# RMS sum-of-squares reductions moved from fp32 matmuls to split fp32r matmuls, with the operands laid over existing buffers

A Trainium2 kernel in raw Bass, reviewed for correctness before it was run.

## The reference

~~~python
import math
import jax, jax.numpy as jnp
from jax import lax
import numpy as np
D_MODEL = 1024
BATCH = 1
SEQ = 512
DEPTH = 1
CHUNK = 64
MIX_WIDTH = D_MODEL
HG_WIDTH = MIX_WIDTH // 2
CONV_WIDTH = MIX_WIDTH - HG_WIDTH
HG_EXPAND = 128
HG_HEADS = HG_WIDTH // HG_EXPAND
HG_DK = HG_EXPAND
HG_DV = HG_WIDTH // HG_HEADS
CONV_K = 3
N_MEM = 256
XA_HEADS = 4
XA_HEAD_DIM = D_MODEL // XA_HEADS
D_FF = ((8 * D_MODEL // 3 + 255) // 256) * 256
IN_COLS = 4 * HG_WIDTH + 3 * CONV_WIDTH
EPS = 1e-6
kernel_name = "hymba_hgrn2_shortconv_macaron_block"
def rmsnorm(x, g):
    xf = x.astype(jnp.float32)
    y = xf * lax.rsqrt(jnp.mean(xf * xf, axis=-1, keepdims=True) + EPS)
    return (y * g.astype(jnp.float32)).astype(x.dtype)
def swiglu(h, w_gu, w_down):
    gate, up = jnp.split(h @ w_gu, 2, axis=-1)
    return (jax.nn.silu(gate) * up) @ w_down
def hgrn2_chunkwise(q, log_f, k, v):
    B, T, H, DK = q.shape
    DV = v.shape[-1]
    n = T // CHUNK
    def to_chunks(a):
        return a.astype(jnp.float32).reshape(B, n, CHUNK, H, a.shape[-1]).transpose(1, 0, 3, 2, 4)
    qc, lfc, kc, vc = to_chunks(q), to_chunks(log_f), to_chunks(k), to_chunks(v)
    causal = jnp.tril(jnp.ones((CHUNK, CHUNK), dtype=bool))
    def step(S, inp):
        qb, lfb, kb, vb = inp
        b = jnp.cumsum(lfb, axis=2)
        diff = b[:, :, :, None, :] - b[:, :, None, :, :]
        decay = jnp.exp(jnp.where(causal[None, None, :, :, None], diff, -jnp.inf))
        attn = jnp.einsum('bhtk,bhtsk,bhsk->bhts', qb, decay, kb)
        o = attn @ vb + jnp.einsum('bhtk,bhkv->bhtv', qb * jnp.exp(b), S)
        b_last = b[:, :, -1:, :]
        S_new = jnp.exp(b_last[:, :, 0, :])[..., None] * S + jnp.einsum(
            'bhsk,bhsv->bhkv', kb * jnp.exp(b_last - b), vb)
        return S_new, o
    S0 = jnp.zeros((B, H, DK, DV), jnp.float32)
    _, o = lax.scan(step, S0, (qc, lfc, kc, vc))
    return o.transpose(1, 0, 3, 2, 4).reshape(B, T, H, DV)
def causal_dwconv(u, w):
    C = u.shape[-1]
    return lax.conv_general_dilated(
        u, w.astype(u.dtype)[:, None, :], window_strides=(1,), padding=[(CONV_K - 1, 0)],
        dimension_numbers=('NWC', 'WIO', 'NWC'), feature_group_count=C)
def token_mixing(h, w_in, lb, hg_norm, conv_w, conv_norm, w_out):
    B, T, _ = h.shape
    p = h @ w_in
    q, fz, i, g, gb, gc, u = jnp.split(
        p, np.cumsum([HG_WIDTH] * 4 + [CONV_WIDTH] * 2).tolist(), axis=-1)
    lbf = lb.astype(jnp.float32)
    f = lbf + (1.0 - lbf) * jax.nn.sigmoid(fz.astype(jnp.float32))
    log_f = jnp.log(f)
    k = 1.0 - f
    shp = (B, T, HG_HEADS, HG_DK)
    o_hg = hgrn2_chunkwise(jax.nn.silu(q).reshape(shp), log_f.reshape(shp),
                           k.reshape(shp), i.reshape(B, T, HG_HEADS, HG_DV))
    o_hg = rmsnorm(o_hg.astype(h.dtype), hg_norm).reshape(B, T, HG_WIDTH) * jax.nn.silu(g)
    o_cv = rmsnorm(gb * causal_dwconv(gc * u, conv_w), conv_norm)
    return jnp.concatenate([o_hg, o_cv], axis=-1) @ w_out
def cross_attention(h, m, wq, wkv, wo):
    B, T, _ = h.shape
    M = m.shape[1]
    q = (h @ wq).reshape(B, T, XA_HEADS, XA_HEAD_DIM)
    k, v = jnp.split(m @ wkv, 2, axis=-1)
    k = k.reshape(B, M, XA_HEADS, XA_HEAD_DIM)
    v = v.reshape(B, M, XA_HEADS, XA_HEAD_DIM)
    s = jnp.einsum('bthd,bmhd->bhtm', q, k).astype(jnp.float32) * (1.0 / math.sqrt(XA_HEAD_DIM))
    pr = jax.nn.softmax(s, axis=-1).astype(v.dtype)
    o = jnp.einsum('bhtm,bmhd->bthd', pr, v).reshape(B, T, D_MODEL)
    return o @ wo
def setup_inputs(seed: int = 0) -> dict:
    key = jax.random.key(seed)
    ks = iter(jax.random.split(key, 32))
    def nrm(shape, scale):
        return jax.random.normal(next(ks), shape, jnp.float32) * scale
    def gain(shape):
        return 1.0 + nrm(shape, 0.02)
    L = DEPTH
    return {
        "x": nrm((BATCH, SEQ, D_MODEL), 1.0),
        "mem": nrm((BATCH, N_MEM, D_MODEL), 1.0),
        "ffn1_norm": gain((L, D_MODEL)),
        "ffn1_w_gu": nrm((L, D_MODEL, 2 * D_FF), D_MODEL ** -0.5),
        "ffn1_w_down": nrm((L, D_FF, D_MODEL), D_FF ** -0.5),
        "mix_norm": gain((L, D_MODEL)),
        "w_in": nrm((L, D_MODEL, IN_COLS), D_MODEL ** -0.5),
        "lb_logits": nrm((DEPTH + 1, HG_WIDTH), 0.5),
        "hg_norm": gain((L, HG_DV)),
        "conv_w": nrm((L, CONV_K, CONV_WIDTH), CONV_K ** -0.5),
        "conv_norm": gain((L, CONV_WIDTH)),
        "w_out": nrm((L, MIX_WIDTH, D_MODEL), MIX_WIDTH ** -0.5),
        "xa_norm": gain((L, D_MODEL)),
        "mem_norm": gain((L, D_MODEL)),
        "xa_wq": nrm((L, D_MODEL, D_MODEL), D_MODEL ** -0.5),
        "xa_wkv": nrm((L, D_MODEL, 2 * D_MODEL), D_MODEL ** -0.5),
        "xa_wo": nrm((L, D_MODEL, D_MODEL), D_MODEL ** -0.5),
        "ffn2_norm": gain((L, D_MODEL)),
        "ffn2_w_gu": nrm((L, D_MODEL, 2 * D_FF), D_MODEL ** -0.5),
        "ffn2_w_down": nrm((L, D_FF, D_MODEL), D_FF ** -0.5),
        "final_norm": gain((D_MODEL,)),
    }
def reference(x, mem, ffn1_norm, ffn1_w_gu, ffn1_w_down, mix_norm, w_in, lb_logits,
              hg_norm, conv_w, conv_norm, w_out, xa_norm, mem_norm, xa_wq, xa_wkv, xa_wo,
              ffn2_norm, ffn2_w_gu, ffn2_w_down, final_norm):
    lower_bounds = jnp.cumsum(jax.nn.softmax(lb_logits.astype(jnp.float32), axis=0), axis=0)
    for l in range(DEPTH):
        x = x + 0.5 * swiglu(rmsnorm(x, ffn1_norm[l]), ffn1_w_gu[l], ffn1_w_down[l])
        x = x + token_mixing(rmsnorm(x, mix_norm[l]), w_in[l], lower_bounds[l],
                             hg_norm[l], conv_w[l], conv_norm[l], w_out[l])
        x = x + cross_attention(rmsnorm(x, xa_norm[l]), rmsnorm(mem, mem_norm[l]),
                                xa_wq[l], xa_wkv[l], xa_wo[l])
        x = x + 0.5 * swiglu(rmsnorm(x, ffn2_norm[l]), ffn2_w_gu[l], ffn2_w_down[l])
    return rmsnorm(x, final_norm)
_drawn_inputs = setup_inputs
def setup_inputs(seed=0):
    import zlib
    import numpy as np
    out = dict(_drawn_inputs(seed))
    spreads = {}
    factors = {'ffn1_norm': 5.079,
     'lb_logits': 3.118,
     'hg_norm': 8.0,
     'conv_norm': 4.782,
     'xa_norm': 8.0,
     'mem_norm': 8.0,
     'ffn2_norm': 8.0,
     'final_norm': 2.952}
    for name, (base, spread) in spreads.items():
        noise = np.random.default_rng([zlib.crc32(name.encode()), seed]).standard_normal(out[name].shape)
        drawn = base * np.exp(spread * noise) if base else spread * noise
        out[name] = __import__('jax').numpy.asarray(drawn.astype(out[name].dtype))
    for name, factor in factors.items():
        out[name] = (out[name] * factor).astype(out[name].dtype)
    return out
~~~

## The kernel before

This version passed the check below.

Parts that the change does not touch are left out, as marked.

~~~python
import concourse.bass as bass
from concourse import mybir
from contextlib import ExitStack
D = 1024
T = 512
KC = D // 128
FF = 2816
FC = FF // 128
HEADS = 4
CC = 4
M = 256
XH = 4
CHUNK = 64
NCH = T // CHUNK
TT = T // 128
EPS = 1e-6
HALVES = [slice(0, T // 2), slice(T // 2, T)]
SLOTS = 4
UNIT = 1024
DOWN_SPLIT = [8, 8, 6]
LEVELS = [32, 16, 8, 4, 2, 1]
NL = len(LEVELS) + 1
MASK_COLS = 64 * len(LEVELS) + 128
U_FFN1 = 0
N_UP = 2 * FC
N_DOWN = KC * len(DOWN_SPLIT)
U_DOWN1 = U_FFN1 + N_UP
U_MIX = U_DOWN1 + N_DOWN
MIX_SLOTS = [("f", 0), ("q", 0), ("v", 0), ("v", 1), ("v", 2), ("v", 3),
# ... lines 30 to 32 left out
U_WOUT = U_MIX + len(MIX_SLOTS)
U_KT = U_WOUT + KC
XA_ORDER = [("q", 0), ("q", 1), ("vx", 0), ("S", 0), ("vx", 1), ("q", 2), ("T", 0), ("q", 3), ("O", 0),
            ("q", 4), ("S", 1), ("q", 5), ("q", 6), ("T", 1), ("S", 2), ("q", 7), ("O", 1), ("T", 2), ("S", 3), ("O", 2)]
XA_OWN = XA_ORDER.index(("T", 2))
XU = {}
# ... lines 39 to 43 left out
U_WO = _u
U_FFN2 = U_WO + KC
U_DOWN2 = U_FFN2 + N_UP
NU = U_DOWN2 + N_DOWN
PRE = 6
ST = 14
OLD = 4
P_UNIT = 2 * (PRE + ST)
Q = T // 2
NF = PRE + ST
TILES = 26 + NF
PARAMS = {}
# ... lines 56 to 60 left out
NPAR = _at
HEAD_START = [1, 7, 12, 17]
HEAD_STEPS = [("A", 0), ("L", 0), ("L", 1), ("L", 2), ("K", 0), ("Q", 0), ("S", 0), ("O", 0), ("N", 0)]
STEPS = [[(kind, h, a) for h in range(HEADS) for r, (kind, a) in enumerate(HEAD_STEPS)
# ... lines 65 to 67 left out
def block_kernel(nc, w_all, x_t, mem_t, params, consts_mask, ident_d, out):
# ... lines 69 to 71 left out
    ALU = mybir.AluOpType
    ACT = mybir.ActivationFunctionType
    AX = mybir.AxisListType
    MULT, ADD, SUB = ALU.mult, ALU.add, ALU.subtract
    ctx = ExitStack()
    with ctx:
        def sb(name, shape, dt=f32, where=ctx):
            return where.enter_context(nc.sbuf_tensor(name, shape, dt))
        def sem(name):
            return ctx.enter_context(nc.semaphore(name))
        raw = sb("raw", [128, SLOTS, UNIT])
        wh = sb("wh", [128, SLOTS, UNIT], f32r)
        wl = sb("wl", [128, SLOTS, UNIT], f32r)
        x = sb("x", [128, KC, T])
        xh = sb("xh", [128, KC, T], f32r)
        xl = sb("xl", [128, KC, T], f32r)
        rstd = sb("rstd", [128, T])
        acc = sb("acc", [128, T])
        sq = sb("sq", [128, 2, T])
        gbuf = sb("gbuf", [128, 2, T])
        ubuf = sb("ubuf", [128, 2, T])
        convV, lf = ubuf[:, 0, :], ubuf[:, 1, :]
        half_tanh = gbuf[:, 0, :]
        ones = sb("ones", [128, 128])
        ident = sb("ident", [128, 128])
        masks = sb("masks", [128, MASK_COLS], u8)
        par = sb("par", [128, NPAR])
        lbs = sb("lbs", [128, 8, HEADS])
        few = sb("few", [128, 2])
        eps, one = few[:, 0:1], few[:, 1:2]
        cols = sb("cols", [128, TT])
        ffn_mem = ExitStack()
        zf = sb("zf", [128, TILES * T], f32, ffn_mem)
        ffn_mem.close()
# ... lines 106 to 117 left out
        HID = 26
# ... lines 119 to 129 left out
        V = sb("V", [128, TT, 512], f32, mix_mem)
        b = sb("b", [128, T], f32, mix_mem)
        restart = sb("restart", [128, T], f32, mix_mem)
        X = sb("X", [128, 2, T], f32, mix_mem)
        attn = sb("attn", [128, TT, 128], f32, mix_mem)
        eb = sb("eb", [128, T], f32, mix_mem)
        kd = sb("kd", [128, T], f32, mix_mem)
        kdT = sb("kdT", [128, TT, 128], f32, mix_mem)
        S = sb("S", [128, NCH - 1, 128], f32, mix_mem)
        osq = sb("osq", [128, T], f32, mix_mem)
        onrm = sb("onrm", [128, T], f32, mix_mem)[:, :]
        convC = sb("convC", [128, T], f32, mix_mem)
        convU = sb("convU", [128, 2 + T], f32, mix_mem)
        convO = sb("convO", [128, CC, T], f32, mix_mem)
        mix_mem.close()
        xa_mem = ExitStack()
        kv_mem = ExitStack()
        memf = sb("memf", [128, KC, M], f32, kv_mem)
        mh = sb("mh", [128, KC, M], f32r, kv_mem)
        ml = sb("ml", [128, KC, M], f32r, kv_mem)
# ... lines 150 to 162 left out
        P = ubuf[:, :, :].rearrange("p a t -> p (a t)").rearrange("p (t m) -> p t m", m=M)
        xa_mem.close()
        bank = [ctx.enter_context(nc.psum_tensor(f"bank{i}", [128, 512], f32)) for i in range(4)]
        score_bank = [ctx.enter_context(nc.psum_tensor(f"score{i}", [128, 512], f32)) for i in range(2)]
        o_bank = ctx.enter_context(nc.psum_tensor("o_bank", [128, 512], f32))
        n_bank = ctx.enter_context(nc.psum_tensor("n_bank", [128, 512], f32))
# ... lines 169 to 236 left out
        q_hi = sem("q_hi")
        q_lo = sem("q_lo")
        xs_done = sem("xs_done")
        xmax_ready = sem("xmax_ready")
        p_exp = sem("p_exp")
        up_added = [sem(f"up_added{i}") for i in range(2)]
        a22_loaded = [sem(f"a22_loaded{i}") for i in range(2)]
        x_old = sem("x_old")
        xn_new = sem("xn_new")
        xn_hi = sem("xn_hi")
        xn_lo = sem("xn_lo")
        t_new = sem("t_new")
        t_hi = sem("t_hi")
        t_lo = sem("t_lo")
        r1_done = sem("r1_done")
        r3_done = sem("r3_done")
        r4_done = sem("r4_done")
        r5_done = sem("r5_done")
        r6_done = sem("r6_done")
# ... lines 256 to 273 left out
        DIFFS = len(LEVELS) + 1
        EXPS = DIFFS + 1
        FN = {s_: i for i, s_ in enumerate([s_ for s_ in MIX_SLOTS if s_[0] in "qfg"])}
        SN = {s_: i for i, s_ in enumerate([s_ for s_ in MIX_SLOTS if s_[0] in "qg"])}
        G_UP1 = 0
        G_DOWN1 = G_UP1 + N_UP
        G_MIX = G_DOWN1 + KC
# ... lines 281 to 290 left out
        G_V = SLOT_GROUP[MIX_SLOTS.index(("v", 0))]
        G_WOUT = g
        G_KT = G_WOUT + KC
# ... lines 294 to 298 left out
        G_WO = g
        G_UP2 = G_WO + KC
        G_DOWN2 = G_UP2 + N_UP
        X_GROUP = [None, G_DOWN1, G_WOUT, G_WO, G_DOWN2]
        Q_X0, Q_X1, Q_CONV, Q_X2, Q_X3, Q_X4 = 0, 8, 16, 20, 28, 36
        n_uses = ["ffn1", "mix", "mixcol"]
        for steps_ in STEPS:
            n_uses += [(kind, h) for kind, h, _ in steps_ if kind in ("Q", "S", "N")]
        n_uses += ["conv", "mem", "xa"]
        n_uses += [(kind, i) for kind, i in XA_ORDER + [("T", 3), ("O", 3)] if kind in ("T", "O")]
        n_uses += ["ffn2", "final"]
        N = {n: i for i, n in enumerate(n_uses)}
        roots = [n for n in n_uses if isinstance(n, str) or n[0] == "N"]
        R = {n: i for i, n in enumerate(roots)}
        def score_no(h, a):
            return NL * h + a
        block = ctx.enter_context(nc.Block())
        @block.sync
        def _(sp):
            for k in range(KC):
                sp.dma_start(x[:, k, :], x_t[k, :, :]).then_inc(x_loaded[k], 16)
                if k == 0:
# ... lines 321 to 387 left out
        def _(act):
            def hi(u):
                slot = u % SLOTS
                act.wait_ge(raw_loaded[slot], u // SLOTS * 16)
                act.wait_ge(unit_used, u + 1 - SLOTS)
                nc.scalar.activation(wh[:, slot, :], raw[:, slot, :], ACT.Copy).then_inc(hi_ready, 1)
            def ahead(u):
                if u + SLOTS < NU:
                    hi(u + SLOTS)
            def ahead_loop(first, i4, c):
# ... lines 398 to 400 left out
                act.wait_ge(unit_used, i4 + (u + 1 - SLOTS))
                nc.scalar.activation(wh[:, slot, :], raw[:, slot, :], ACT.Copy).then_inc(hi_ready, 1)
            def square(src, n):
                if n >= 2:
                    act.wait_ge(sq_added, n - 1)
                nc.scalar.activation(sq[:, n % 2, :], src, ACT.Square).then_inc(sq_ready, 1)
            def new_x(phase, m, qn, split=True, i=None):
                xs = x[:, m, :] if i is None else x[:, bass.ds(i * 4 + m, 1), :].rearrange("p a t -> p (a t)")
                if i is None:
                    act.wait_ge(group_read, X_GROUP[phase] + m + 5)
                if split:
# ... lines 412 to 414 left out
                    else:
                        dst = xh[:, bass.ds(i * 4 + m, 1), :].rearrange("p a t -> p (a t)")
                        gcol = par[:, bass.ds(i * 4 + (gain[name] + m), 1)]
                    nc.scalar.activation(dst, xs, ACT.Copy, scale=gcol).then_inc(x_hi, 1)
                if i is None and qn + m >= 2:
                    act.wait_ge(sq_added, qn + m - 1)
                nc.scalar.activation(sq[:, (qn + m) % 2, :], xs, ACT.Square).then_inc(sq_ready, 1)
            own = [0]
            def link(ins):
                own[0] += 1
                ins.then_inc(act_step, 1)
                act.wait_ge(act_step, own[0])
            def inverse_root(name, dst, src, width):
                if name not in ("ffn1", "mixcol"):
                    act.preload_act_table_set("natural_log_exp_and_others")
                act.wait_ge(n_done, N[name] + 1)
                link(nc.scalar.activation(dst, src, ACT.Ln, bias=eps, scale=1.0 / width))
                nc.scalar.activation(dst, dst, ACT.Exp, scale=-0.5).then_inc(rms_ready, 1)
            def ffn(norm, which):
                u0, g0, hb = (U_FFN1, G_UP1, 0) if which == 0 else (U_FFN2, G_UP2, FC)
                n0 = ST * which
                def silu(j):
                    act.wait_ge(group_read, g0 + 2 * j + 5)
# ... lines 438 to 443 left out
                def x_split(i):
# ... lines 445 to 447 left out
                    else:
                        act.wait_ge(unit_used, u0 + 2 * OLD)
                    nc.scalar.activation(xh[:, 2 * i:2 * i + 2, :], xn[:, 2 * i:2 * i + 2, :], ACT.Copy).then_inc(xn_hi, 1)
                def t_split(o):
                    act.wait_ge(t_new, 4 * which + o + 1)
                    nc.scalar.activation(t_h[o], t_f[o], ACT.Copy).then_inc(t_hi, 1)
                def a22_split(p, at, used):
                    act.wait_ge(a22_loaded[p], at)
                    act.wait_ge(unit_used, used)
                    nc.scalar.activation(a22_h[p], a22[p], ACT.Copy).then_inc(a22_hi, 1)
                def g2_split(u, at, used):
                    slot = u % SLOTS
                    act.wait_ge(up_added[slot // 2], at)
                    act.wait_ge(unit_used, used)
                    nc.scalar.activation(wh[:, slot, :], raw[:, slot, :], ACT.Copy).then_inc(hi_ready, 1)
                def pair(j, i=None):
                    p = j % 2
# ... lines 465 to 467 left out
                    act.wait_ge(unit_used, u + us)
                    nc.scalar.activation(sum_h, sums, ACT.Copy).then_inc(sums_hi, 1)
                    act.wait_ge(r1_done, n + 1)
                    nc.scalar.activation(p1[p], E_bank[p], ACT.Copy).then_inc(p1_kept, 1)
                    if i is None:
                        ahead(us - 2)
# ... lines 474 to 485 left out
                    act.wait_ge(r5_done, n + 1)
                    nc.scalar.activation(p5, c_bank[p], ACT.Copy).then_inc(p5_kept, 1)
                    act.wait_ge(r6_done, n + 1)
                    nc.scalar.activation(v2, E_bank[p], ACT.Copy).then_inc(v2_kept, 1)
                    act.wait_ge(gate_made, n + 1)
                    nc.scalar.activation(gbuf[:, p, :], gbuf[:, p, :], ACT.Silu).then_inc(silu_ready, 1)
                def hid_split(n):
                    if n == NF // 2 - 1:
                        act.wait_ge(group_read, g0 + P_UNIT + 4)
                    nc.scalar.activation(tiles(zr, 2 * n, 2), tiles(zf, HID + 2 * n, 2), ACT.Copy).then_inc(hid_hi, 2)
                def hid_last(j):
                    act.wait_ge(group_read, g0 + 2 * j + 2 + 4)
# ... lines 498 to 550 left out
                if which == 0:
                    with act.Fori(0, KC // 4) as i:
                        for m in range(4):
                            for c in range(nd):
                                if c == nd - 1:
                                    act.wait_ge(group_read, i * 4 + (X_GROUP[phase] + m + 5))
                                    act.wait_ge(sq_added, i * 4 + (qn + m - 1))
                                ahead_loop(ud, i * (4 * nd), m * nd + c)
                            new_x(phase, m, qn, True, i)
# ... lines 560 to 573 left out
            for k in range(KC):
# ... lines 575 to 582 left out
                act.wait_ge(x_loaded[k], 16)
                nc.scalar.activation(xh[:, k, :], x[:, k, :], ACT.Copy, scale=pcol("ffn1", k)).then_inc(x_hi, 1)
                if k > 0:
                    square(x[:, k - 1, :], Q_X0 + k - 1)
            square(x[:, KC - 1, :], Q_X0 + KC - 1)
            act.wait_ge(consts_ready, 3)
            act.wait_ge(lb_diff, 1)
            nc.scalar.activation(lbs[:, 1:3, :], lbs[:, 1:3, :], ACT.Exp).then_inc(lb_exp, 1)
# ... lines 591 to 595 left out
            def step(kind, h, a):
# ... lines 597 to 605 left out
                if kind == "L" and (h, a) != (0, 0):
                    decays(h, a)
                if kind == "K":
                    act.wait_ge(diff_ready, DIFFS * (h + 1))
                    nc.scalar.activation(kd[:, :], kd[:, :], ACT.Exp).then_inc(exp_ready, 1)
                    nc.scalar.activation(eb[:, :], b[:, :], ACT.Exp).then_inc(exp_ready, 1)
                if kind == "O":
                    act.wait_ge(o_done, h + 1)
                    nc.scalar.activation(osq[:, :], o_bank[:, :], ACT.Square).then_inc(osq_ready, 1)
                if kind == "N":
                    inverse_root(("N", h), osq[:, :], n_bank[:, :], 128)
                    act.wait_ge(cat_new, h + 1)
                    nc.scalar.activation(cat_h[:, h, :], onrm, ACT.Copy).then_inc(cat_hi, 1)
            for at, (kind, c) in enumerate(MIX_SLOTS):
                if at == 0:
                    inverse_root("mix", rstd[:, :], n_bank[:, :], D)
                if at == 1:
                    inverse_root("mixcol", cols[:, :], n_bank[:, 0:TT], D)
                if kind in "qfg":
# ... lines 625 to 634 left out
                if at == len(MIX_SLOTS) - 2:
                    act.wait_ge(cat_lo, HEADS)
                    act.dma_start(memf[:, :, :], mem_t).then_inc(mem_loaded, 16)
                if kind == "B":
# ... lines 639 to 641 left out
            for c in range(CC):
                act.wait_ge(cat_new, HEADS + c + 1)
                nc.scalar.activation(cat_h[:, HEADS + c, :], convO[:, c, :], ACT.Copy).then_inc(cat_hi, 1)
            act.wait_ge(mem_loaded, 16)
            for k in range(KC):
                if k >= 2:
                    act.wait_ge(msq_added, k)
                nc.scalar.activation(msq[:, k % 2, :], memf[:, k, :], ACT.Square).then_inc(msq_ready, 1)
            for m in range(KC):
                ahead(U_WOUT + m)
                if m == 1:
                    inverse_root("mem", rstd[:, 0:M], n_bank[:, 0:M], D)
                new_x(2, m, Q_X2)
                for k in range(2 * (m - 2), 2 * (m - 1)) if 2 <= m < 6 else ():
                    act.wait_ge(mem_norm, k + 1)
                    nc.scalar.activation(mh[:, k, :], memf[:, k, :], ACT.Copy).then_inc(mem_hi, 1)
            for g in range(KC):
                ahead(U_KT + g)
                if g == 3:
                    inverse_root("xa", rstd[:, :], n_bank[:, :], D)
                act.wait_ge(unit_used, U_KT + g + 1)
                nc.scalar.activation(kTh[:, g, :], bank[(G_KT + g) % 4][:, 0:M], ACT.Copy).then_inc(kv_hi, 1)
            for kind, i in XA_ORDER + [("T", 3), ("O", 3)]:
                if kind == "q":
                    act.wait_ge(group_read, XG["q", i] + 5)
                    nc.scalar.activation(qhl[:, (i // 2) % 2, 0, i % 2, :], gbuf[:, i % 2, :], ACT.Copy)\
                        .then_inc(q_hi, 1)
                    ahead(XU["q", i])
                if kind == "vx":
# ... lines 671 to 673 left out
                    for t in range(2):
                        nc.scalar.activation(vxh[:, t, 512 * i:512 * i + 512], bank[(XG["vx", i] + t) % 4][:, :],
                                             ACT.Copy).then_inc(kv_hi, 1)
                if kind == "S":
                    act.wait_ge(xmax_ready, i + 1)
                    if i > 0:
                        act.wait_ge(n_done, N["T", i - 1] + 1)
                    for t in range(TT):
                        nc.scalar.activation(P[:, t, :], score_bank[t // 2][:, (t % 2) * M:(t % 2 + 1) * M], ACT.Exp,
                                             bias=smax[:, t:t + 1], scale=1.0 / 16, accum_out=ssum[:, t:t + 1])\
                            .then_inc(p_exp, 1)
                if kind == "T":
                    act.wait_ge(n_done, N["T", i] + 1)
                    for t, bk in enumerate((o_bank, n_bank)):
                        nc.scalar.activation(pTh[:, t, :], bk[:, :], ACT.Copy).then_inc(pt_hi, 1)
                if kind == "O":
                    act.wait_ge(n_done, N["O", i] + 1)
                    for d, bk in enumerate((o_bank, n_bank)):
                        nc.scalar.activation(cat_h[:, 2 * i + d, :], bk[:, :], ACT.Copy).then_inc(cat_hi, 1)
            for m in range(KC):
                ahead(U_WO + m)
                new_x(3, m, Q_X3)
            ffn("ffn2", 1)
            act.preload_act_table_set("natural_log_exp_and_others")
            act.wait_ge(sq_added, Q_X4 + KC - 2)
            for h, bk in enumerate((n_bank, o_bank)):
                act.wait_ge(x_half, h + 1)
                nc.scalar.activation(sq[:, 1, HALVES[h]], x[:, KC - 1, HALVES[h]], ACT.Square).then_inc(sq_half, 1)
                act.wait_ge(n_done, N["final"] + h + 1)
                link(nc.scalar.activation(rstd[:, HALVES[h]], bk[:, HALVES[h]], ACT.Ln, bias=eps, scale=1.0 / D))
                nc.scalar.activation(rstd[:, HALVES[h]], rstd[:, HALVES[h]], ACT.Exp, scale=-0.5).then_inc(rms_ready, 1)
        @block.vector
        def _(dve):
            steps = [0]
            def link(ins):
                steps[0] += 1
                ins.then_inc(dve_step, 1)
                dve.wait_ge(dve_step, steps[0])
                return ins
            V_ = nc.vector
            V_.memset(ones[:, :], 1.0).then_inc(consts_ready, 1)
            V_.memset(one, 1.0).then_inc(consts_ready, 1)
            V_.memset(eps, EPS).then_inc(consts_ready, 1)
            link(V_.memset(acc[:, :], 0.0))
            V_.memset(rstd[:, :], 0.0).then_inc(group_read, 4)
            V_.memset(cols[:, :], 0.0).then_inc(c21_read, 2)
            dve.wait_ge(piece_loaded[0], 16)
            V_.tensor_copy(wh[:, :, 0:128], raw[:, :, 0:128]).then_inc(first_hi, 1)
            dve.wait_ge(par_loaded, 16)
            l0 = par[:, PARAMS["lb"]:PARAMS["lb"] + HEADS]
            l1 = par[:, PARAMS["lb"] + HEADS:PARAMS["lb"] + 2 * HEADS]
            link(V_.tensor_tensor(lbs[:, 0, :], l0, l1, ALU.max))
            V_.tensor_tensor(lbs[:, 1, :], l0, lbs[:, 0, :], SUB)
            V_.tensor_tensor(lbs[:, 2, :], l1, lbs[:, 0, :], SUB).then_inc(lb_diff, 1)
            def chunk_lo(phase, m, qn, i=None, split=True):
                off = 0 if i is None else i * 4
                if split:
# ... lines 731 to 736 left out
                    dve.wait_ge(x_hi, off + (KC * phase + m + 1))
                    V_.scalar_tensor_tensor(out=dl, in0=xs, scalar=gcol, in1=dh.bitcast(f32), op0=MULT, op1=SUB)\
                        .then_inc(x_lo, 1)
                add_squares(qn + m, off)
            def add_squares(n, off=0):
                dve.wait_ge(sq_ready, off + (n + 1))
                if n > 0:
                    dve.wait_ge(sq_added, off + n)
                V_.tensor_tensor(acc[:, :], acc[:, :], sq[:, n % 2, :], ADD).then_inc(sq_added, 1)
            def norm_of(name):
                dve.wait_ge(rms_ready, R[name] + 1)
                if name not in ("ffn1", "ffn2", "mix"):
                    clear()
            cleared = [0]
            def clear():
                cleared[0] += 1
                V_.memset(acc[:, :], 0.0).then_inc(acc_clear, 1)
                dve.wait_ge(acc_clear, cleared[0])
            def update_x(m, g, u, scale, i=None, nd=1):
                off = 0 if i is None else i * 4
# ... lines 757 to 760 left out
            def ffn(norm, which):
# ... lines 762 to 783 left out
                def x_low(i):
                    dve.wait_ge(xn_hi, 4 * which + i + 1)
                    two = slice(2 * i, 2 * i + 2)
                    V_.tensor_tensor(xl[:, two, :], xn[:, two, :], xh[:, two, :].bitcast(f32), SUB).then_inc(xn_lo, 2)
                B11, B12, B21, B22 = xn[:, 0:4, 0:Q], xn[:, 0:4, Q:T], xn[:, 4:8, 0:Q], xn[:, 4:8, Q:T]
                def t_make(o):
# ... lines 790 to 801 left out
                def t_low(o):
                    dve.wait_ge(t_hi, 4 * which + o + 1)
                    V_.tensor_tensor(t_l[o], t_f[o], t_h[o].bitcast(f32), SUB).then_inc(t_lo, 1)
                def unit_low(u, off=None):
                    slot = u % SLOTS
                    dve.wait_ge(hi_ready, u + 1 if off is None else off + (u + 1))
                    V_.tensor_tensor(wl[:, slot, :], raw[:, slot, :], wh[:, slot, :].bitcast(f32), SUB).then_inc(lo_ready, 1)
                def sums_make(p, n, refill=True):
                    if refill:
                        dve.wait_ge(sums_lo, n)
# ... lines 812 to 1015 left out
            def step(kind, h, a):
# ... lines 1017 to 1043 left out
                if kind == "Q":
                    take_scores(h, 6)
                    dve.wait_ge(exp_ready, EXPS * (h + 1))
                    V_.tensor_tensor(qb[:, h % 2, :], qb[:, h % 2, :], eb[:, :], MULT).then_inc(qd_ready, 1)
                    dve.wait_ge(n_done, N["Q", h] + 1)
                    V_.tensor_copy(kdT[:, :, :], n_bank[:, :].rearrange("p (t k) -> p t k", t=TT))\
                        .then_inc(kdT_ready, 1)
                if kind == "S":
                    dve.wait_ge(n_done, N["S", h] + 1)
                    for c in range(NCH - 1):
                        u = (n_bank, o_bank)[c % 2][:, 128 * (c // 2):128 * (c // 2 + 1)]
                        if c == 0:
                            ins = V_.tensor_copy(S[:, 0, :], u)
                        else:
                            ins = V_.scalar_tensor_tensor(out=S[:, c, :], in0=S[:, c - 1, :],
                                                          scalar=eb[:, CHUNK * (c + 1) - 1:CHUNK * (c + 1)],
                                                          in1=u, op0=MULT, op1=ADD)
                        ins.then_inc(S_ready, 1)
                        dve.wait_ge(S_ready, (NCH - 1) * h + c + 1)
                if kind == "N":
                    dve.wait_ge(rms_ready, R["N", h] + 1)
                    V_.tensor_tensor(onrm, o_bank[:, :], osq[:, :], MULT).then_inc(o_read, 1)
                    dve.wait_ge(o_read, h + 1)
                    dve.wait_ge(silu_done, SN["g", h] + 1)
                    V_.scalar_tensor_tensor(out=onrm, in0=onrm, scalar=pcol("hgn", 0),
                                            in1=gb[:, h % 2, :], op0=MULT, op1=MULT).then_inc(cat_new, 1)
                    dve.wait_ge(cat_hi, h + 1)
                    V_.tensor_tensor(cat_l[:, h, :], onrm, cat_h[:, h, :].bitcast(f32), SUB)\
                        .then_inc(cat_lo, 1)
            for at, (kind, c) in enumerate(MIX_SLOTS):
                g = SLOT_GROUP[at]
# ... lines 1075 to 1122 left out
            for c in range(CC + 1):
                if c < CC:
                    V_.scalar_tensor_tensor(out=convO[:, c, :], in0=convO[:, c, :], scalar=pcol("convn", c),
                                            in1=osq[:, :], op0=MULT, op1=MULT).then_inc(cat_new, 1)
                if c > 0:
                    dve.wait_ge(cat_hi, HEADS + c)
                    V_.tensor_tensor(cat_l[:, HEADS + c - 1, :], convO[:, c - 1, :],
                                     cat_h[:, HEADS + c - 1, :].bitcast(f32), SUB).then_inc(cat_lo, 1)
            clear()
            V_.memset(rstd[:, M:2 * M], 0.0).then_inc(msq_added, 1)
# ... lines 1133 to 1136 left out
            for m in range(KC):
                update_x(m, G_WOUT, U_WOUT, 1.0)
                if m == 2:
                    dve.wait_ge(rms_ready, R["mem"] + 1)
                for k in range(2 * (m - 2), 2 * (m - 1)) if 2 <= m < 6 else ():
                    V_.scalar_tensor_tensor(out=memf[:, k, :], in0=memf[:, k, :], scalar=pcol("mem", k),
                                            in1=rstd[:, 0:M], op0=MULT, op1=MULT).then_inc(mem_norm, 1)
                chunk_lo(2, m, Q_X2)
                for k in range(2 * (m - 2), 2 * (m - 1)) if 2 <= m < 6 else ():
                    dve.wait_ge(mem_hi, k + 1)
                    V_.tensor_tensor(ml[:, k, :], memf[:, k, :], mh[:, k, :].bitcast(f32), SUB).then_inc(mem_lo, 1)
            for g in range(KC):
                dve.wait_ge(kv_hi, g + 1)
                V_.tensor_tensor(kTl[:, g, :], bank[(G_KT + g) % 4][:, 0:M], kTh[:, g, :].bitcast(f32), SUB)\
                    .then_inc(group_read, 1)
            norm_of("xa")
            for kind, i in XA_ORDER + [("T", 3), ("O", 3)]:
                if kind == "q":
                    g = XG["q", i]
                    dve.wait_ge(unit_used, XU["q", i] + 1)
                    V_.tensor_tensor(gbuf[:, i % 2, :], bank[g % 4][:, :], rstd[:, :], MULT).then_inc(group_read, 1)
                    dve.wait_ge(q_hi, i + 1)
                    slot = (i // 2) % 2
                    V_.tensor_tensor(qhl[:, slot, 1, i % 2, :], gbuf[:, i % 2, :], qhl[:, slot, 0, i % 2, :].bitcast(f32),
                                     SUB).then_inc(q_lo, 1)
                if kind == "vx":
                    for t in range(2):
                        cs = slice(512 * i, 512 * i + 512)
                        dve.wait_ge(kv_hi, KC + 2 * i + t + 1)
                        V_.tensor_tensor(vxl[:, t, cs], bank[(XG["vx", i] + t) % 4][:, :],
                                         vxh[:, t, cs].bitcast(f32), SUB).then_inc(group_read, 1)
                if kind == "S":
                    dve.wait_ge(xs_done, i + 1)
# ... lines 1170 to 1183 left out
                if kind == "O":
                    for d, bk in enumerate((o_bank, n_bank)):
                        dve.wait_ge(cat_hi, KC + 2 * i + d + 1)
                        V_.tensor_tensor(cat_l[:, 2 * i + d, :], bk[:, :], cat_h[:, 2 * i + d, :].bitcast(f32), SUB)\
                            .then_inc(cat_lo, 1)
            for m in range(KC):
                update_x(m, G_WO, U_WO, 1.0)
# ... lines 1191 to 1213 left out
        def _(pe):
# ... lines 1215 to 1220 left out
            def group(u, g, x_phase=None, src=(xh, xl), cols_=T, ready=None, release=None):
# ... lines 1222 to 1233 left out
                last.then_inc(unit_used, 1)
            def n_wait(name):
                if N[name] == 0:
                    return
# ... lines 1238 to 1240 left out
                elif prev[0] == "S":
                    pe.wait_ge(S_ready, (NCH - 1) * (prev[1] + 1))
                elif prev[0] == "T":
                    pe.wait_ge(pt_lo, 2 * prev[1] + 2)
                elif prev[0] == "O":
                    pe.wait_ge(cat_lo, KC + 2 * prev[1] + 2)
                else:
                    pe.wait_ge(rms_ready, R[prev] + 1)
            def sum_squares(name, added):
                pe.wait_ge(sq_added, added)
                n_wait(name)
                nc.tensor.matmul(n_bank[:, :], ones[:, :], acc[:, :], start=True, stop=True)\
                    .then_inc(n_done, 1)
            def ffn(which, norm, qn):
                u0, g0, hb = (U_FFN1, G_UP1, 0) if which == 0 else (U_FFN2, G_UP2, FC)
                ph = 0 if which == 0 else 3
                if which == 0:
                    pe.wait_ge(group_read, SLOTS)
                    for k in range(KC - 2):
# ... lines 1260 to 1394 left out
            def final_sum(h):
                if h == 0:
                    pe.wait_ge(sq_added, Q_X4 + KC - 1)
                    n_wait("final")
                bk = (n_bank, o_bank)[h][:, HALVES[h]]
                nc.tensor.matmul(bk, ones[:, :], acc[:, HALVES[h]], start=True, stop=False)
                pe.wait_ge(sq_half, h + 1)
                nc.tensor.matmul(bk, ones[:, :], sq[:, 1, HALVES[h]], start=False, stop=True).then_inc(n_done, 1)
            pe.wait_ge(consts_ready, 1)
            for _ in range(8):
                nc.tensor.matmul(n_bank[:, 0:128], ones[:, :], ones[:, :], start=True, stop=True)
            ffn(0, "ffn1", Q_X0)
            def step(kind, h, a):
# ... lines 1408 to 1426 left out
                if kind == "Q":
                    pe.wait_ge(kd_ready, h + 1)
                    if h == 0:
                        pe.wait_ge(ident_loaded, 16)
                    n_wait(("Q", h))
                    for t in range(TT):
                        ts = slice(128 * t, 128 * t + 128)
                        last = nc.tensor.transpose(n_bank[:, ts], kd[:, ts], ident[:, :])
                    last.then_inc(n_done, 1)
                if kind == "S":
                    pe.wait_ge(kdT_ready, h + 1)
                    pe.wait_ge(group_read, G_V + TT + 4)
                    n_wait(("S", h))
                    if h > 0:
                        pe.wait_ge(o_read, h)
                    for half, bk in enumerate((n_bank, o_bank)):
                        for c in range(half, NCH - 1, 2):
                            rows = slice(64 * half, 64 * half + 64)
                            last = nc.tensor.matmul(bk[:, 128 * (c // 2):128 * (c // 2 + 1)],
                                                    kdT[rows, c // 2, :], V[rows, c // 2, 128 * h:128 * h + 128],
                                                    start=True, stop=True)
                    last.then_inc(n_done, 1)
                if kind == "O":
                    pe.wait_ge(S_ready, (NCH - 1) * (h + 1))
# ... lines 1451 to 1453 left out
                        nc.tensor.matmul(o_bank[:, ts], V[:, t, 128 * h:128 * h + 128], attn[:, t, :],
                                         start=(t == 0), stop=False, skip_group_check=True)
                    pe.wait_ge(qd_ready, h + 1)
                    for c in range(1, NCH):
                        cs = slice(CHUNK * c, CHUNK * c + CHUNK)
                        last = nc.tensor.matmul(o_bank[:, cs], S[:, c - 1, :], qb[:, h % 2, cs],
                                                start=False, stop=(c == NCH - 1), skip_group_check=True)
                    last.then_inc(o_done, 1)
                if kind == "N":
                    pe.wait_ge(osq_ready, h + 1)
                    n_wait(("N", h))
                    nc.tensor.matmul(n_bank[:, :], ones[:, :], osq[:, :], start=True, stop=True).then_inc(n_done, 1)
            for at, (kind, c) in enumerate(MIX_SLOTS):
                u = U_MIX + at
                if kind == "v":
                    pe.wait_ge(lo_ready, u + 1)
                    for t in range(TT):
                        g = G_V + t
                        if c == 0:
                            pe.wait_ge(group_read, g + 1)
                        for kk in range(2):
# ... lines 1475 to 1483 left out
                if at == 1:
                    n_wait("mixcol")
                    for t in range(TT):
                        last = nc.tensor.matmul(n_bank[:, t:t + 1], acc[:, 128 * t:128 * t + 128], ones[:, 0:1],
                                                start=True, stop=True)
                    last.then_inc(n_done, 1)
                for st in STEPS[at]:
                    step(*st)
            def together(u0, g0, at_k, ready):
# ... lines 1493 to 1495 left out
                for k in range(KC - 3):
                    pe.wait_ge(cat_lo, ready + k + 1)
                    for c in range(4):
                        if k == 0:
# ... lines 1500 to 1502 left out
                    if k in at_k:
                        at_k[k]()
                pe.wait_ge(cat_lo, ready + KC)
                for c in range(4):
                    part(c, KC - 3)
                    part(c, KC - 2)
                    part(c, KC - 1).then_inc(unit_used, 1)
            def out_part(c, ks):
                for k in ks:
                    if c == 0:
                        pe.wait_ge(cat_lo, k + 1)
                    if k == 0:
                        pe.wait_ge(lo_ready, U_WOUT + c + 1)
# ... lines 1516 to 1530 left out
            pe.wait_ge(msq_added, KC + 1)
            n_wait("mem")
            nc.tensor.matmul(n_bank[:, 0:M], ones[:, :], rstd[:, M:2 * M], start=True, stop=True).then_inc(n_done, 1)
            for m in range(4, KC):
                group(U_WOUT + m, G_WOUT + m, src=(cat_h, cat_l))
# ... lines 1536 to 1637 left out
def kernel(**inputs):
# ... lines 1639 to 1653 left out
    args = [nc.dram_tensor(n, a.shape, mybir.dt.from_np(a.dtype), kind="ExternalInput").ap() for n, a in arrays.items()]
    out = nc.dram_tensor("out_t", (KC, 128, T), mybir.dt.float32, kind="ExternalOutput").ap()
# ... lines 1656 to 1660 left out
~~~

## The change

The cross-partition sums of squares for the mix, cross-attention and second FFN norms, and for the four HGRN head norms, were plain fp32 matmuls against a matrix of ones. Each summand is now split into a rounded fp32r high part, made on ScalarE, and an fp32r remainder, made on VectorE. TensorE accumulates two fp32r products against `ones_r`. To save SBUF, `sqr` takes over the storage of `sq`, and `osq_l` and `osq_h` take over `osq` and `onrm` at times when the old contents are dead.

~~~diff
--- before.py
+++ after.py
@@ -86,14 +86,18 @@
         xh = sb("xh", [128, KC, T], f32r)
         xl = sb("xl", [128, KC, T], f32r)
         rstd = sb("rstd", [128, T])
         acc = sb("acc", [128, T])
-        sq = sb("sq", [128, 2, T])
+        sq_mem = ExitStack()
+        sq = sb("sq", [128, 2, T], f32, sq_mem)
+        sq_mem.close()
+        sqr = sb("sqr", [128, 2, T], f32r)
         gbuf = sb("gbuf", [128, 2, T])
         ubuf = sb("ubuf", [128, 2, T])
         convV, lf = ubuf[:, 0, :], ubuf[:, 1, :]
         half_tanh = gbuf[:, 0, :]
         ones = sb("ones", [128, 128])
+        ones_r = sb("ones_r", [128, 128], f32r)
         ident = sb("ident", [128, 128])
         masks = sb("masks", [128, MASK_COLS], u8)
         par = sb("par", [128, NPAR])
         lbs = sb("lbs", [128, 8, HEADS])
@@ -135,10 +139,14 @@
         eb = sb("eb", [128, T], f32, mix_mem)
         kd = sb("kd", [128, T], f32, mix_mem)
         kdT = sb("kdT", [128, TT, 128], f32, mix_mem)
         S = sb("S", [128, NCH - 1, 128], f32, mix_mem)
-        osq = sb("osq", [128, T], f32, mix_mem)
-        onrm = sb("onrm", [128, T], f32, mix_mem)[:, :]
+        o_mem = ExitStack()
+        osq = sb("osq", [128, T], f32, o_mem)
+        onrm = sb("onrm", [128, T], f32, o_mem)[:, :]
+        o_mem.close()
+        osq_l = sb("osq_l", [128, T], f32r, mix_mem)
+        osq_h = sb("osq_h", [128, T], f32r, mix_mem)
         convC = sb("convC", [128, T], f32, mix_mem)
         convU = sb("convU", [128, 2 + T], f32, mix_mem)
         convO = sb("convO", [128, CC, T], f32, mix_mem)
         mix_mem.close()
@@ -242,8 +250,13 @@
         up_added = [sem(f"up_added{i}") for i in range(2)]
         a22_loaded = [sem(f"a22_loaded{i}") for i in range(2)]
         x_old = sem("x_old")
         xn_new = sem("xn_new")
+        acc_hi = sem("acc_hi")
+        acc_lo = sem("acc_lo")
+        osq_hi = sem("osq_hi")
+        osq_lo = sem("osq_lo")
+        ones_ready = sem("ones_ready")
         xn_hi = sem("xn_hi")
         xn_lo = sem("xn_lo")
         t_new = sem("t_new")
         t_hi = sem("t_hi")
@@ -307,8 +320,9 @@
         n_uses += ["conv", "mem", "xa"]
         n_uses += [(kind, i) for kind, i in XA_ORDER + [("T", 3), ("O", 3)] if kind in ("T", "O")]
         n_uses += ["ffn2", "final"]
         N = {n: i for i, n in enumerate(n_uses)}
+        SPLIT = {"mix": 0, "xa": 1, "ffn2": 2}
         roots = [n for n in n_uses if isinstance(n, str) or n[0] == "N"]
         R = {n: i for i, n in enumerate(roots)}
         def score_no(h, a):
             return NL * h + a
@@ -423,9 +437,14 @@
             def link(ins):
                 own[0] += 1
                 ins.then_inc(act_step, 1)
                 act.wait_ge(act_step, own[0])
+            def acc_split(name):
+                act.wait_ge(sq_added, {"mix": Q_X1, "xa": Q_X2, "ffn2": Q_X3}[name] + KC)
+                nc.scalar.activation(sqr[:, 0, :], acc[:, :], ACT.Copy).then_inc(acc_hi, 1)
             def inverse_root(name, dst, src, width):
+                if name in ("mix", "ffn2"):
+                    acc_split(name)
                 if name not in ("ffn1", "mixcol"):
                     act.preload_act_table_set("natural_log_exp_and_others")
                 act.wait_ge(n_done, N[name] + 1)
                 link(nc.scalar.activation(dst, src, ACT.Ln, bias=eps, scale=1.0 / width))
@@ -611,8 +630,12 @@
                     nc.scalar.activation(eb[:, :], b[:, :], ACT.Exp).then_inc(exp_ready, 1)
                 if kind == "O":
                     act.wait_ge(o_done, h + 1)
                     nc.scalar.activation(osq[:, :], o_bank[:, :], ACT.Square).then_inc(osq_ready, 1)
+                    act.wait_ge(osq_ready, h + 1)
+                    if h > 0:
+                        act.wait_ge(cat_lo, h)
+                    nc.scalar.activation(osq_h[:, :], osq[:, :], ACT.Copy).then_inc(osq_hi, 1)
                 if kind == "N":
                     inverse_root(("N", h), osq[:, :], n_bank[:, :], 128)
                     act.wait_ge(cat_new, h + 1)
                     nc.scalar.activation(cat_h[:, h, :], onrm, ACT.Copy).then_inc(cat_hi, 1)
@@ -654,8 +677,9 @@
                 new_x(2, m, Q_X2)
                 for k in range(2 * (m - 2), 2 * (m - 1)) if 2 <= m < 6 else ():
                     act.wait_ge(mem_norm, k + 1)
                     nc.scalar.activation(mh[:, k, :], memf[:, k, :], ACT.Copy).then_inc(mem_hi, 1)
+            acc_split("xa")
             for g in range(KC):
                 ahead(U_KT + g)
                 if g == 3:
                     inverse_root("xa", rstd[:, :], n_bank[:, :], D)
@@ -712,8 +736,10 @@
                 return ins
             V_ = nc.vector
             V_.memset(ones[:, :], 1.0).then_inc(consts_ready, 1)
             V_.memset(one, 1.0).then_inc(consts_ready, 1)
+            dve.wait_ge(consts_ready, 1)
+            V_.tensor_copy(ones_r[:, :], ones[:, :]).then_inc(ones_ready, 1)
             V_.memset(eps, EPS).then_inc(consts_ready, 1)
             link(V_.memset(acc[:, :], 0.0))
             V_.memset(rstd[:, :], 0.0).then_inc(group_read, 4)
             V_.memset(cols[:, :], 0.0).then_inc(c21_read, 2)
@@ -742,9 +768,14 @@
                 dve.wait_ge(sq_ready, off + (n + 1))
                 if n > 0:
                     dve.wait_ge(sq_added, off + n)
                 V_.tensor_tensor(acc[:, :], acc[:, :], sq[:, n % 2, :], ADD).then_inc(sq_added, 1)
+            def acc_low(name):
+                dve.wait_ge(acc_hi, SPLIT[name] + 1)
+                V_.tensor_tensor(sqr[:, 1, :], acc[:, :], sqr[:, 0, :].bitcast(f32), SUB).then_inc(acc_lo, 1)
             def norm_of(name):
+                if name in ("mix", "ffn2"):
+                    acc_low(name)
                 dve.wait_ge(rms_ready, R[name] + 1)
                 if name not in ("ffn1", "ffn2", "mix"):
                     clear()
             cleared = [0]
@@ -1060,8 +1091,10 @@
                                                           in1=u, op0=MULT, op1=ADD)
                         ins.then_inc(S_ready, 1)
                         dve.wait_ge(S_ready, (NCH - 1) * h + c + 1)
                 if kind == "N":
+                    dve.wait_ge(osq_hi, h + 1)
+                    V_.tensor_tensor(osq_l[:, :], osq[:, :], osq_h[:, :].bitcast(f32), SUB).then_inc(osq_lo, 1)
                     dve.wait_ge(rms_ready, R["N", h] + 1)
                     V_.tensor_tensor(onrm, o_bank[:, :], osq[:, :], MULT).then_inc(o_read, 1)
                     dve.wait_ge(o_read, h + 1)
                     dve.wait_ge(silu_done, SN["g", h] + 1)
@@ -1144,8 +1177,9 @@
                 chunk_lo(2, m, Q_X2)
                 for k in range(2 * (m - 2), 2 * (m - 1)) if 2 <= m < 6 else ():
                     dve.wait_ge(mem_hi, k + 1)
                     V_.tensor_tensor(ml[:, k, :], memf[:, k, :], mh[:, k, :].bitcast(f32), SUB).then_inc(mem_lo, 1)
+            acc_low("xa")
             for g in range(KC):
                 dve.wait_ge(kv_hi, g + 1)
                 V_.tensor_tensor(kTl[:, g, :], bank[(G_KT + g) % 4][:, 0:M], kTh[:, g, :].bitcast(f32), SUB)\
                     .then_inc(group_read, 1)
@@ -1246,8 +1280,15 @@
                     pe.wait_ge(cat_lo, KC + 2 * prev[1] + 2)
                 else:
                     pe.wait_ge(rms_ready, R[prev] + 1)
             def sum_squares(name, added):
+                if name in SPLIT:
+                    pe.wait_ge(acc_lo, SPLIT[name] + 1)
+                    n_wait(name)
+                    pe.wait_ge(ones_ready, 1)
+                    nc.tensor.matmul(n_bank[:, :], ones_r[:, :], sqr[:, 0, :], start=True, stop=False)
+                    nc.tensor.matmul(n_bank[:, :], ones_r[:, :], sqr[:, 1, :], start=False, stop=True).then_inc(n_done, 1)
+                    return
                 pe.wait_ge(sq_added, added)
                 n_wait(name)
                 nc.tensor.matmul(n_bank[:, :], ones[:, :], acc[:, :], start=True, stop=True)\
                     .then_inc(n_done, 1)
@@ -1459,11 +1500,13 @@
                         last = nc.tensor.matmul(o_bank[:, cs], S[:, c - 1, :], qb[:, h % 2, cs],
                                                 start=False, stop=(c == NCH - 1), skip_group_check=True)
                     last.then_inc(o_done, 1)
                 if kind == "N":
-                    pe.wait_ge(osq_ready, h + 1)
+                    pe.wait_ge(osq_lo, h + 1)
                     n_wait(("N", h))
-                    nc.tensor.matmul(n_bank[:, :], ones[:, :], osq[:, :], start=True, stop=True).then_inc(n_done, 1)
+                    pe.wait_ge(ones_ready, 1)
+                    nc.tensor.matmul(n_bank[:, :], ones_r[:, :], osq_h[:, :], start=True, stop=False)
+                    nc.tensor.matmul(n_bank[:, :], ones_r[:, :], osq_l[:, :], start=False, stop=True).then_inc(n_done, 1)
             for at, (kind, c) in enumerate(MIX_SLOTS):
                 u = U_MIX + at
                 if kind == "v":
                     pe.wait_ge(lo_ready, u + 1)
~~~

## The check

The check is the build for the chip, then a run in the instruction-level simulator with its race detector on. The run must end, and the outputs must be finite and agree with the reference within bounds. The ways it can end:

A. it passes
B. a data race: two accesses to the same memory (SBUF, PSUM or DRAM) that nothing orders, a PSUM bank conflict among them
C. a semaphore race: a wait that different increments can meet, or an increment or clear that is not ordered with a wait and can change what the wait sees
D. deadlock or hang: instructions wait on each other for ever, whether the build finds the cycle, the simulator stops, or the run times out
E. NaN or inf turns up in an output or on the way
F. wrong values: finite, but they differ from the reference by more than the check allows
G. a read of memory that was never written or still holds another tile's data, or an access out of bounds
H. the build refuses the kernel: no space, an operand or instruction that the hardware rules do not allow, or a check of the builder such as low-precision accumulation
I. the chip stops the program with an error

## The review, before the run

**Aliases.** `sq_mem.close()` comes before `sqr`, so `sqr` lies on `sq`. `o_mem` frees `osq` and `onrm`, then `osq_l` and `osq_h` are allocated in that order. So `osq_l` lies on `osq` and `osq_h` on `onrm`. This is the pattern already used for `zf`.

**`sqr[:, 0]`.** ACT writes it after `sq_added` reaches `Q_X1`, `Q_X2` or `Q_X3` plus `KC`, which is 16, 28 or 36. The adds are numbered 0–7, 8–15, 16–19 (conv), 20–27 and 28–35, so every square of that norm has been read by then.

**`sqr[:, 1]`.** DVE writes it after `acc_hi` 1, 2 or 3. Through ACT's wait this also follows DVE's own last read of `sq[:, 1]`.

**Reuse of `sq`.** PE reads both halves and only the second matmul increments `n_done`. ACT waits for that in `inverse_root` before the next square (conv, `new_x(3)`, X4). Safe.

**`acc`.** ACT's read is covered by `acc_hi`. DVE clears it only after `rms_ready`. For mix, `acc` survives until `mixcol` has used it. Safe.

**Head norm, trip by trip.**
- ACT squares into `osq` after `o_done`. PE's S step waits `o_read` ≥ h, so the old rstd in `osq` is already dead.
- The copy into `osq_h` waits for its own `osq_ready` and then for `cat_lo` ≥ h. By then heads 0..h-1 have finished with `onrm`: DVE's subtraction increments `cat_lo` and follows `cat_hi`.
- DVE subtracts in place, `osq_l` over `osq`, after `osq_hi`; input and output addresses match exactly.
- PE waits `osq_lo`. ACT's Ln overwrites `osq` only after `n_done`. DVE overwrites `onrm` only after `rms_ready`. Each step is ordered.
- The conv norm reuses `osq` after head 3, when ACT has already passed `n_done` and `cat_new`.

**Constants.** `ones_r` is copied after `consts_ready` ≥ 1, and the `ones` memset is the first increment. PE already uses the same wait. Both new matmul sites wait `ones_ready`.

**PSUM.** `start=True, stop=False` and then `start=False, stop=True` cover the same full bank, with nothing between them. `n_wait` still guards the earlier reader.

**Space and dtypes.** Only `ones_r` adds SBUF, 512 bytes per partition. The visible permanent buffers plus `zf` come to roughly 206 KB, so about 206.5 KB after the change. The Trainium skill's SBUF page puts the usable space near 208 KiB. Copy to f32r and subtraction into f32r are forms already used for `xh` and `wl`. Five more semaphores are unlikely to reach the limit.

**Numerics.** Ones are exact, and high plus rounded remainder keeps close to fp32 accuracy. Every aliased element is written before it is read, so no NaN should enter.

**Deadlock, the least trusted place.** PE's reduction used to need only DVE's adds. It now also needs ACT to reach `acc_split` and DVE to reach `acc_low`. Anything either does earlier in program order must not depend on PE work after the reduction.
- xa: both calls are hoisted before the g loop, although `inverse_root` sits at g == 3 behind `ahead` calls that wait on PE. That avoids the cycle.
- mix: `inverse_root("mix")` is ACT's first act at slot 0, before any `ahead(U_MIX)`. DVE needs rstd for its first evacuation, so `norm_of` should come first there too.
- ffn2: the order of `inverse_root`, `norm_of` and `sum_squares` is in left-out lines. An `ahead` ahead of `inverse_root` that needs a unit PE uses only after the reduction would hang. Rstd is needed before `silu(0)`, which suggests an early position, but the visible code does not prove it.
- heads: PE's N now meets DVE's N. ACT's N already had to meet DVE's N through `cat_new`, and PE runs its slot's group before its steps, so no cycle appears.

Chances: A 77%, B 5%, C 2%, D 9%, E 1%, F 2%, G 1%, H 3%, I 0%.

Forecast: A

## The result

The version passed the check. It also gave the right result on a Trainium2 chip.

## An earlier try

An earlier version of this change deadlocked:

~~~text
DeadlockException: Deadlock detected!
simulate(): machine quiescent with 19 timeline(s) still parked — deadlock:
  core 0 I-1341: parked on SemWait { wait: SyncWait { sync_type: semaphore, id: 142, ant_name: Some("n_done"), wait_mode: sem_ge_imm, wait_value: Some(18), wait_reg: None }, receive_overhead_ns: 8 }
  core 0 I-1343: parked on DeviceAcquire { device: Engine { engine: Activation, component: WAIT_STAGE }, role: OTHER, parts: DeviceParts { mask: 65535, mode: 0 } }
  core 0 I-1345: parked on DeviceAcquire { device: Engine { engine: Activation, component: WAIT_STAGE }, role: OTHER, parts: DeviceParts { mask: 65535, mode: 0 } }
  core 0 I-1347: parked on DeviceAcquire { device: Engine { engine: Activation, component: WAIT_STAGE }, role: OTHER, parts: DeviceParts { mask: 65535, mode: 0 } }
  core 0 I-2994: parked on SemWait { wait: SyncWait { sync_type: semaphore, id: 178, ant_name: Some("kv_hi"), wait_mode: sem_ge_imm, wait_value: Some(4), wait_reg: None }, receive_overhead_ns: 7 }
  core 0 I-2996: parked on DeviceAcquire { device: Engine { engine: DVE, component: WAIT_STAGE }, role: OTHER, parts: DeviceParts { mask: 65535, mode: 0 } }
[cut]
~~~

From that version to this one:

~~~diff
--- before.py
+++ after.py
@@ -432,22 +432,24 @@
                     nc.scalar.activation(dst, xs, ACT.Copy, scale=gcol).then_inc(x_hi, 1)
                 if i is None and qn + m >= 2:
                     act.wait_ge(sq_added, qn + m - 1)
                 nc.scalar.activation(sq[:, (qn + m) % 2, :], xs, ACT.Square).then_inc(sq_ready, 1)
             own = [0]
             def link(ins):
                 own[0] += 1
                 ins.then_inc(act_step, 1)
                 act.wait_ge(act_step, own[0])
+            def acc_split(name):
+                act.wait_ge(sq_added, {"mix": Q_X1, "xa": Q_X2, "ffn2": Q_X3}[name] + KC)
+                nc.scalar.activation(sqr[:, 0, :], acc[:, :], ACT.Copy).then_inc(acc_hi, 1)
             def inverse_root(name, dst, src, width):
-                if name in SPLIT:
-                    act.wait_ge(sq_added, {"mix": Q_X1, "xa": Q_X2, "ffn2": Q_X3}[name] + KC)
-                    nc.scalar.activation(sqr[:, 0, :], acc[:, :], ACT.Copy).then_inc(acc_hi, 1)
+                if name in ("mix", "ffn2"):
+                    acc_split(name)
                 if name not in ("ffn1", "mixcol"):
                     act.preload_act_table_set("natural_log_exp_and_others")
                 act.wait_ge(n_done, N[name] + 1)
                 link(nc.scalar.activation(dst, src, ACT.Ln, bias=eps, scale=1.0 / width))
                 nc.scalar.activation(dst, dst, ACT.Exp, scale=-0.5).then_inc(rms_ready, 1)
             def ffn(norm, which):
                 u0, g0, hb = (U_FFN1, G_UP1, 0) if which == 0 else (U_FFN2, G_UP2, FC)
                 n0 = ST * which
                 def silu(j):
@@ -670,18 +672,19 @@
                 nc.scalar.activation(msq[:, k % 2, :], memf[:, k, :], ACT.Square).then_inc(msq_ready, 1)
             for m in range(KC):
                 ahead(U_WOUT + m)
                 if m == 1:
                     inverse_root("mem", rstd[:, 0:M], n_bank[:, 0:M], D)
                 new_x(2, m, Q_X2)
                 for k in range(2 * (m - 2), 2 * (m - 1)) if 2 <= m < 6 else ():
                     act.wait_ge(mem_norm, k + 1)
                     nc.scalar.activation(mh[:, k, :], memf[:, k, :], ACT.Copy).then_inc(mem_hi, 1)
+            acc_split("xa")
             for g in range(KC):
                 ahead(U_KT + g)
                 if g == 3:
                     inverse_root("xa", rstd[:, :], n_bank[:, :], D)
                 act.wait_ge(unit_used, U_KT + g + 1)
                 nc.scalar.activation(kTh[:, g, :], bank[(G_KT + g) % 4][:, 0:M], ACT.Copy).then_inc(kv_hi, 1)
             for kind, i in XA_ORDER + [("T", 3), ("O", 3)]:
                 if kind == "q":
                     act.wait_ge(group_read, XG["q", i] + 5)
@@ -760,22 +763,24 @@
                     dve.wait_ge(x_hi, off + (KC * phase + m + 1))
                     V_.scalar_tensor_tensor(out=dl, in0=xs, scalar=gcol, in1=dh.bitcast(f32), op0=MULT, op1=SUB)\
                         .then_inc(x_lo, 1)
                 add_squares(qn + m, off)
             def add_squares(n, off=0):
                 dve.wait_ge(sq_ready, off + (n + 1))
                 if n > 0:
                     dve.wait_ge(sq_added, off + n)
                 V_.tensor_tensor(acc[:, :], acc[:, :], sq[:, n % 2, :], ADD).then_inc(sq_added, 1)
+            def acc_low(name):
+                dve.wait_ge(acc_hi, SPLIT[name] + 1)
+                V_.tensor_tensor(sqr[:, 1, :], acc[:, :], sqr[:, 0, :].bitcast(f32), SUB).then_inc(acc_lo, 1)
             def norm_of(name):
-                if name in SPLIT:
-                    dve.wait_ge(acc_hi, SPLIT[name] + 1)
-                    V_.tensor_tensor(sqr[:, 1, :], acc[:, :], sqr[:, 0, :].bitcast(f32), SUB).then_inc(acc_lo, 1)
+                if name in ("mix", "ffn2"):
+                    acc_low(name)
                 dve.wait_ge(rms_ready, R[name] + 1)
                 if name not in ("ffn1", "ffn2", "mix"):
                     clear()
             cleared = [0]
             def clear():
                 cleared[0] += 1
                 V_.memset(acc[:, :], 0.0).then_inc(acc_clear, 1)
                 dve.wait_ge(acc_clear, cleared[0])
             def update_x(m, g, u, scale, i=None, nd=1):
@@ -1167,18 +1172,19 @@
                 if m == 2:
                     dve.wait_ge(rms_ready, R["mem"] + 1)
                 for k in range(2 * (m - 2), 2 * (m - 1)) if 2 <= m < 6 else ():
                     V_.scalar_tensor_tensor(out=memf[:, k, :], in0=memf[:, k, :], scalar=pcol("mem", k),
                                             in1=rstd[:, 0:M], op0=MULT, op1=MULT).then_inc(mem_norm, 1)
                 chunk_lo(2, m, Q_X2)
                 for k in range(2 * (m - 2), 2 * (m - 1)) if 2 <= m < 6 else ():
                     dve.wait_ge(mem_hi, k + 1)
                     V_.tensor_tensor(ml[:, k, :], memf[:, k, :], mh[:, k, :].bitcast(f32), SUB).then_inc(mem_lo, 1)
+            acc_low("xa")
             for g in range(KC):
                 dve.wait_ge(kv_hi, g + 1)
                 V_.tensor_tensor(kTl[:, g, :], bank[(G_KT + g) % 4][:, 0:M], kTh[:, g, :].bitcast(f32), SUB)\
                     .then_inc(group_read, 1)
             norm_of("xa")
             for kind, i in XA_ORDER + [("T", 3), ("O", 3)]:
                 if kind == "q":
                     g = XG["q", i]
                     dve.wait_ge(unit_used, XU["q", i] + 1)
~~~

## Which parts matter

Each of these was run through the same check:

- the change without its part at lines 1148 to 1465 (from `for g in range(KC):`) of the kernel before: failed with a data race ("RaceCondition: Single-core race (core 0) / READ(osq) without proper synchronization with prior op WRITE(osq) which is Activation instruction #265, but this READ is only synchronized with Activation instructions through #264. / Prior Instruction I-1040 : ACT Activation wait:S[n_done]>=6 out=[dt.float32@osq_set:[[512, 128], [1, 512]]] in=[dt.float32@n_bank_set:[[512, 128], [1, 512]], dt.float32@few_set:[[2, 128], [1, 1]], 0.0078125, 0] func=ActivationFunctionType.Ln  update:S[act_step]++1")

## Why

**The xa norm: the earlier try decides.**
- In that version ACT's loop over `g` made `kTh` copies for g = 0, 1, 2, which brought `kv_hi` to 3. At g == 3 it entered `inverse_root("xa", ...)`. There it made the high part and waited at `act.wait_ge(n_done, N[name] + 1)`, ahead of its fourth copy.
- `N["xa"]` is 17: ffn1, mix and mixcol, then twelve head entries, conv and mem stand before it. The wait is therefore for 18, as the log shows.
- DVE's loop at g = 3 waited for `kv_hi` 4, also in the log. Its subtraction sat after the whole loop, inside `norm_of("xa")`.
- PE raises `n_done` to 18 only after `acc_lo` reaches 2. So ACT waited for PE, PE for DVE's subtraction, and DVE for ACT's fourth copy. PE's own record is cut; its link comes from `sum_squares`.

Now `acc_low("xa")` stands before DVE's loop and `acc_split("xa")` before ACT's. ACT's split needs `sq_added` 28, which DVE has supplied in its `m` loop before it reaches `acc_low`. The split needs nothing from the `g` loop. Moving only DVE's half might have been enough: not run.

**The head norm: the run with a part left out decides.** That run removed `acc_low("xa")` and both PE changes. PE then raised `n_done` after the old matmul on `osq`, without waiting for the remainder.
- The race names an ACT Ln writing `osq` at `n_done` 6 with scale 1/128. The sixth use is the norm of the first head, since its Q and S take the two uses before it.
- The message does not name the reader. DVE's `osq[:, :]` minus `osq_h` fits: it waits for `osq_hi`, which an earlier ACT instruction raises, and not for the Ln.
- In the full change `pe.wait_ge(osq_lo, h + 1)` precedes the matmuls, and Ln waits for their `n_done`. That chain orders DVE's read before ACT's overwrite.

**Overlaid storage.**
- `osq_l` takes the bytes of `osq`, and `osq_h` those of `onrm`. The subtraction is in place at equal addresses and is the last use of the raw squares. With the two allocations swapped, ACT's Copy would overwrite `osq` with its rounded form, and the remainder could not be made from the raw squares (not run).
- `act.wait_ge(cat_lo, h)` keeps `osq_h` off `onrm` until DVE has finished the previous head's `cat_l`. Whether DVE's program order, through `qd_ready` and PE's `o_done`, would keep that order without it was not run.
- `sqr` lies on `sq`. ACT next writes `sq` only after it has passed `n_done` for that norm, and only the second matmul raises it.

**Counts.** The splits run in the order mix, xa, ffn2, so `acc_hi` and `acc_lo` reach 1, 2, 3, as `SPLIT` expects. Each pair of matmuls adds one to `n_done`. An increment on both would let later `n_done` waits pass early (not run).

**Not settled.**
- The earlier try stopped at xa, so only the final pass shows that ffn2 has no cycle; its order is in lines left out.
- Nothing shown tells whether the race detector matches overlaid tensors by address.
- The gain in time and the margin in accuracy are not shown.

## On a chip

The result states that this version also gave the right answer on a Trainium2 chip, so the simulator pass does not stand alone. The Trainium skill's VectorE page reports stale reads between consecutive instructions of one engine with no semaphore. Waits such as `act.wait_ge(osq_ready, h + 1)` cover that case in the new code, though the chip result shown does not exclude a rare timing-dependent failure.

## The review in hindsight

The forecast of A was right. The deciding step was to take deadlock as the main danger and test, for each norm, whether ACT or DVE needed later PE work before its share of the split. The head chain, "PE waits `osq_lo`. ACT's Ln overwrites `osq` only after `n_done`.", is the ordering whose loss the run with a part left out turned into a race.

One reason was wrong. For xa the review put the danger in "`ahead` calls that wait on PE". The cycle in the earlier try ran through DVE: its loop waits for `kv_hi` 4, which ACT gives only after `inverse_root` at g == 3. Laying DVE's `dve.wait_ge(kv_hi, g + 1)` beside ACT's loop would have shown why `acc_low("xa")` cannot follow that loop.

The space estimate labelled as KB a total that is in KiB, and it covered only the visible buffers. The build's acceptance settles the fit, not that sum. The doubt about ffn2 was fair, since its order is in lines left out.

## What to carry to other kernels

When a step that needed one engine now needs three, place each engine's new share in its own program order and check that nothing before it waits, directly or through another engine, for the result of the step. A helper that is called late on one engine, after a loop fed by another engine, can close a cycle, as the xa norm did in the earlier try. When a consumer starts to read a derived copy, check that its completion, or another wait, also orders the instruction that made the copy before any overwrite of the source, because the source may be overwritten on that signal; here `osq_lo` before `n_done` carries that order.
